# A change to a kernel

A Trainium2 kernel in raw Bass. Each change is traced through the code before it is run; then its result is given, and at the end why.

## The inputs

From the reference program:

~~~python
D_MODEL = 1024
BATCH = 1
SEQ = 256
DEPTH = 2
CHUNK = 64
Q_BLOCK = 128
N_MIXERS = 3
EPS = 1e-6
RET_HEADS = 4
RET_DK = D_MODEL
RET_DV = 2 * D_MODEL
RET_HK = RET_DK // RET_HEADS
RET_HV = RET_DV // RET_HEADS
RET_IN = 2 * RET_DK + 2 * RET_DV
ROPE_BASE = 10000.0
FOX_HEADS = 16
FOX_HD = 64
FOX_W = FOX_HEADS * FOX_HD
FOX_IN = 4 * FOX_W + FOX_HEADS
FOX_FORGET_BIAS = 2.0
GLA_HEADS = 4
GLA_DK = D_MODEL // 2
GLA_DV = D_MODEL
GLA_HK = GLA_DK // GLA_HEADS
GLA_HV = GLA_DV // GLA_HEADS
GLA_RANK = 16
GLA_TAU = 16.0
GLA_IN = 2 * GLA_DK + 2 * GLA_DV + GLA_RANK
MAX_POS_OFFSET = 100000
DEPTH_2 = 1
ATTN_WIDTH = D_MODEL // 2
ATTN_HEADS = 8
ATTN_HEAD_DIM = ATTN_WIDTH // ATTN_HEADS
DILATED_PAIRS = ((128, 1), (512, 4), (2048, 16))
ATTN_BLOCK = 128
ROPE_THETA = 10000.0
HGRN_WIDTH = D_MODEL - ATTN_WIDTH
HGRN_EXPAND = 128
HGRN_HEADS = HGRN_WIDTH // HGRN_EXPAND
HGRN_CHUNK = 16
MIX_WIDTH = ATTN_WIDTH + HGRN_WIDTH
NORM_EPS = 1e-6
_drawn_inputs = setup_inputs
def setup_inputs(seed=0):
    out = dict(first_inputs(seed))
    for name, value in second_inputs(seed + 1).items():
        if name != "x":
            out[name + "_2"] = value
    return out
def setup_inputs(seed=0):
    import zlib
    import numpy as np
    out = dict(_drawn_inputs(seed))
    spreads = {}
    factors = {'norm_g': 4.666,
     'fox_b_f': 3.889,
     'fox_q_gain': 8.0,
     'fox_k_gain': 8.0,
     'final_g': 4.754,
     'norm1_w_2': 4.29,
     'hgrn_norm_w_2': 6.869,
     'norm2_w_2': 4.286,
     'final_norm_w_2': 2.716}
    for name, (base, spread) in spreads.items():
        noise = np.random.default_rng([zlib.crc32(name.encode()), seed]).standard_normal(out[name].shape)
        drawn = base * np.exp(spread * noise) if base else spread * noise
        out[name] = __import__('jax').numpy.asarray(drawn.astype(out[name].dtype))
    for name, factor in factors.items():
        out[name] = (out[name] * factor).astype(out[name].dtype)
    return out
~~~

## The kernel

This version passes the check below. Parts that the changes do not touch are left out, as marked.

~~~python
from contextlib import ExitStack
import concourse.bass as bass
import numpy as np
from concourse import mybir
P = 128
D = 1024
S = 256
EPS = 1e-6
FF = 2816
NEG = -1.0e30
F32 = mybir.dt.float32
F32R = mybir.dt.float32r
# ... lines 13 to 21 left out
def constants():
    t = np.zeros((P, C_END), np.float32)
    i = np.arange(P)
    row, col = i[:, None], i[None, :]
# ... lines 26 to 51 left out
    for n in range(7):
        m = 1 << n
        t[:, C_LVL + 128 * (n + 1):C_LVL + 128 * (n + 2)] = (
            (row // (2 * m) == col // (2 * m)) & (row // m % 2 == 0) & (col // m % 2 == 1))
# ... lines 56 to 65 left out
    def wait_ge(self, sem, n):
        if n > self.passed.get(id(sem), 0):
            self.passed[id(sem)] = n
            self.eng.wait_ge(sem, n)
NR, NH, UW = 8, 3, 1024
def rows_of(W, c0, w, k0, nk):
    return W[k0 * P:(k0 + nk) * P, c0:c0 + w].rearrange("(k p) n -> p k n", p=P)
# ... lines 73 to 90 left out
    after = (-1, 0, 1, 2, 3, 6, 9, 13, 16, 18, 20, 23, 25, 27, 30, 32, 34, 35, 36, 38, 39, 40, 41, 42)
# ... lines 92 to 120 left out
SPLIT_ORDER = [0, 2, 1, 3, 4, 5, 6, 7, 8, 9, 10, 11]
SUMMED = [(0,), (1,), (2, 3), (4, 5), (6, 7)]
VECTOR_ROWS = [4, 4, 7, 7, 7]
def program(nc, x_in, c_in, pos_in, mod_w, mod_b, norm_g, ret_w_in, ret_w_out, fox_w_in, fox_b_f,
            fox_q_gain, fox_k_gain, fox_w_out, final_g, norm1_w, w_in2, lb_logits, hgrn_nw, w_out2,
            norm2_w, w_gate_up, w_down, final_nw, consts, out):
    with ExitStack() as ctx:
        def sb(name, shape, dt=F32):
            return ctx.enter_context(nc.sbuf_tensor(name, shape, dt))
        sig = Signals(lambda name: ctx.enter_context(nc.semaphore(name)))
# ... lines 131 to 133 left out
        ahi = sb("ahi", [P, 30, S], F32R)
        alo = sb("alo", [P, 30, S], F32R)
        x = sb("x", [P, 2, D])
        acc = sb("acc", [P, 3 * D])
        gate = sb("gate", [P, 2, D])
# ... lines 139 to 151 left out
        st = sb("st", [P, 80])
        arena = sb("arena", [P, 13888])
        rowc = sb("rowc", [8, P])
        n1f = sb("n1f", [P, 8])
# ... lines 156 to 166 left out
        T = [ctx.enter_context(nc.psum_tensor(f"T{i}", [P, 512], F32)) for i in range(4)]
        Z = G + T
# ... lines 169 to 171 left out
        def col(t, k):
            return t[:, k:k + 1]
        g_col = cols[:, 0:16].rearrange("p (a k) -> p a k", a=2)
        n1_col, n2_col, hn_col, lb_col = cols[:, 16:24], cols[:, 24:32], cols[:, 32:36], cols[:, 36:44]
# ... lines 176 to 183 left out
        def sums_of(k, a):
            return (G[a] if k == 0 else T[a] if k == 1 else T[2 + k % 2])[:, 256 + a:257 + a]
        stage0 = gate[:, 0, :].rearrange("p (z n) -> p z n", z=4)
        cs = gate[:, 1, 512:1024].rearrange("p (f m n) -> p f m n", f=2, m=2)
# ... lines 188 to 196 left out
        xn1 = acc[:, 0:2048].rearrange("p (m d) -> p m d", m=2)
# ... lines 198 to 208 left out
        f2 = arena[:, 4096:6144].rearrange("p (m d) -> p m d", m=2)
# ... lines 210 to 219 left out
        mix = xn1
        qA = gate[:, 1, :].rearrange("p (b n) -> p b n", b=4)
# ... lines 222 to 224 left out
        PTw = gate[:, 0, :].rearrange("p (r n) -> p r n", r=2)
# ... lines 226 to 244 left out
        bank_of = {}
# ... lines 246 to 253 left out
        def _(e):
# ... lines 255 to 258 left out
            ready = {}
            products_n = [0]
            def bank(name, sem, n, i=None):
                if i is None:
                    i = at[0] % 4
                    at[0] += 1
                if ring[i] is not None:
                    on_.wait_ge(*ring[i])
                ring[i] = (sem, n)
                bank_of[name] = i
                return T[i]
            def products(u, m, accs, a0, first, last):
# ... lines 271 to 274 left out
                for k in range(2):
                    kt = a0 + k
                    on_.wait_ge(*ready[kt, m])
                    ah, al = ahi[:, kt, m * P:(m + 1) * P], alo[:, kt, m * P:(m + 1) * P]
# ... lines 279 to 303 left out
            t = bank("c", sig["cact"], 1)
            e.transpose(t[:, 0:8], rowc[:, :], idf[0:8, 0:8]).then_inc(sig["c_turned"], 1)
            keep_warm(20)
            turns = [0]
# ... lines 308 to 320 stand in the diff
                transposes(T[2 + k % 2], [xn0[:, m, k * P:(k + 1) * P] for m in range(2)], "x0_turned")
            def own_rows(g, i, a):
                r0 = VECTOR_ROWS[g]
                for r in range(r0, 8):
# ... lines 325 to 333 left out
            def summed(k):
                for m in range(2):
                    ready[k, m] = (sig["x0"], k + 1)
# ... lines 337 to 354 left out
            def rows_unit(u, k, columns=(0, 1)):
                on_.wait_ge(sig["used"], item_of[u] + 1)
                on_.wait_ge(*ready[k, 0])
                j = u % NH
                for c in columns:
                    wh, wl = whi[:, j, c * 512:(c + 1) * 512], wlo[:, j, c * 512:(c + 1) * 512]
                    for m in range(2):
                        ah, al = ahi[:, k, m * P:(m + 1) * P], alo[:, k, m * P:(m + 1) * P]
# ... lines 363 to 369 left out
            def turn_rows():
                on_.wait_ge(sig["filled"], 1)
                on_.wait_ge(sig["rows_in"], 16 * 9)
                t = bank("rows", sig["rows_read"], 3)
# ... lines 374 to 398 left out
            def turn_qk(n):
                on_.wait_ge(sig["rope"], 4 * n + 4)
                t = bank(("qk", n), sig["qk"], n + 1)
                transposes(t, [qr[:, n % 2, i * P:(i + 1) * P] for i in range(4)], "qk_turned")
            def scores(h):
                on_.wait_ge(sig["qk"], 6 + 2 * (h // 2))
                t = bank(("scores", h), sig["ST"], h + 1)
# ... lines 406 to 423 left out
            def weigh(h):
                on_.wait_ge(sig["vh"], 2 * h + 2)
                on_.wait_ge(sig["ST"], h + 1)
                t = bank(("weigh", h, 0), sig["normed"], 2 * h + 1)
                e.matmul(t[:, :], ST[:, h, 0:128], vh[:, h % 2, 0, :], start=True, stop=True).then_inc(sig["weigh"], 1)
                t = bank(("weigh", h, 1), sig["normed"], 2 * h + 2)
# ... lines 430 to 432 left out
            def left(tiles, slot, sem, n, at_bank=None):
                on_.wait_ge(sig[sem], n)
                i = lefts[0] = lefts[0] + 1
                t = bank(("left", i), sig["left_lo"], i, at_bank)
                transposes(t, tiles, "left_turned")
                for k in range(2):
                    for m in range(2):
                        ready[slot + k, m] = (sig["left_lo"], i)
# ... lines 441 to 443 left out
            def after_ss(part):
                if part == 0:
                    on_.wait_ge(sig["used"], SS1 + 1)
                    bank("ss1", sig["mod1"], 2)
                t = T[bank_of["ss1"]]
# ... lines 449 to 452 left out
            def gate_rows(layer, item, sums):
                on_.wait_ge(sig["used"], item + 1)
                for n in range(2):
                    t = bank(("gate", layer, n), sig["gate"], 2 * layer + n + 1)
# ... lines 457 to 489 left out
            on_.wait_ge(sig["xn1"], 1)
            for k0 in (0, 4):
                x_turn(xn1, k0, 0)
            t = bank("warm", sig["warm"], 1)
# ... lines 494 to 496 left out
            for n, (k0, m) in zip((0, 1, 2, 3), ((0, 0), (4, 0), (0, 1), (4, 1))):
                x_ready(0, k0, m, n)
            def turn_heads(n):
                m = n % 2
                on_.wait_ge(sig["hd"], n + 1)
                t = bank(("heads", n), sig["heads"], n + 1)
                transposes(t, [hd[:, m, i * P:(i + 1) * P] for i in range(4)], "heads_turned")
            def cum_turn():
                on_.wait_ge(sig["cum_parts"], 6)
                on_.wait_ge(sig["masks"], 1)
                t = bank("cumT", sig["cumT"], 1)
# ... lines 508 to 510 left out
            def cumulate():
                on_.wait_ge(sig["log_f"], 2)
                on_.wait_ge(sig["small_in"], 64)
                t = bank("cum", sig["cum"], 1)
# ... lines 515 to 519 left out
            on_.wait_ge(sig["xn1"], 2)
            for k0 in (0, 4):
                x_turn(xn1, k0, 1)
# ... lines 523 to 530 left out
            t = bank("forget", sig["forget"], 1)
            nhi, nlo = ahi[:, 29, 0:P], ahi[:, 29, P:2 * P]
            for k in range(8):
                on_.wait_ge(*ready[k, 0])
                on_.wait_ge(*ready[k, 1])
                wh, wl = nhi[:, k * 16:(k + 1) * 16], nlo[:, k * 16:(k + 1) * 16]
                e.matmul(t[0:16, 0:S], wh, ahi[:, k, :], start=k == 0, stop=False)
                e.matmul(t[0:16, 0:S], wl, ahi[:, k, :], start=False, stop=False)
                d = e.matmul(t[0:16, 0:S], wh, alo[:, k, :], start=False, stop=k == 7)
            d.then_inc(sig["forget_pe"], 1)
            on_.wait_ge(sig["forget"], 1)
            t = bank("forget_t", sig["forget"], 2)
# ... lines 543 to 573 left out
            def logits(name, groups, g, q, k, off_mask, sums=False):
# ... lines 575 to 579 left out
                t = [bank((name, "logits", g + z), sig[f"{name}_exp"], g + z + 1, z) for z in range(2)]
                for z in range(2):
                    mask_first(t[z], m, off_mask)
                if sums:
                    for i in range(4):
                        for z in range(2):
                            r, h, j = slice(64 * z, 64 * z + 48), heads[z][i // (m + 1)], i % (m + 1)
                            e.matmul(t[z][:, i * P:(i + 1) * P], selb[r, h:h + 1].to_broadcast([48, P]), cumT[r, j * P:(j + 1) * P],
                                     start=False, stop=False)
                for a in range(n):
                    for z in range(2):
                        b, half = heads[z][a] // 2, slice(64 * z, 64 * z + 64)
# ... lines 592 to 594 left out
            def values(name, groups, g, PT, v):
                m, heads = groups[g]
                on_.wait_ge(sig[f"{name}_turned"], g + 1)
                t = bank((name, "values", g), sig[f"{name}_out"], 2 * g + 2, 3)
# ... lines 599 to 603 left out
            def flip(name, g, PB):
                on_.wait_ge(sig[f"{name}_exp"], g + 1)
                t = bank((name, "flip", g), sig[f"{name}_turned"], g + 1, 2)
# ... lines 607 to 629 left out
            for k in range(4):
# ... lines 631 to 634 left out
                elif k == 3:
                    gate_rows(1, GATE1, gate[:, 1, :])
# ... lines 637 to 679 left out
            for n, (k0, m) in zip((4, 5, 6, 7), ((0, 0), (0, 1), (4, 0), (4, 1))):
                x_ready(16, k0, m, n)
            def turn_four(name, n, src, sem, v):
                on_.wait_ge(sig[sem], v)
                t = bank((name, n), sig[name], n + 1)
                transposes(t, [src[:, i * P:(i + 1) * P] for i in range(4)], f"{name}_turned")
            def level(n):
# ... lines 687 to 690 left out
                if n == 8:
                    t = bank("level8", sig["far"], 1)
# ... lines 693 to 696 left out
                for m in range(2):
                    t = bank(("level", n, m), sig["near"], 2 * n + m + 1)
# ... lines 699 to 778 left out
                    left_mix(0, ("win_out", 8), 0)
            for m in range(2):
                freed(0, m, "sgb", m + 1)
            on_.wait_ge(sig["vb"], 2)
# ... lines 783 to 789 stand in the diff
                    if m == 0:
                        d = e.matmul(o, SH[:, 0, h, :], vv[:, 0, :], start=True, stop=True)
                    else:
                        e.matmul(o, SH[:, 1, h, :], vv[:, 0, :], start=True, stop=False)
                        d = e.matmul(o, SH[:, 2, h, :], vv[:, 1, :], start=False, stop=True)
                d.then_inc(sig["hg_values"], 1)
            for n in range(4):
# ... lines 797 to 801 left out
                elif n >= 2:
                    left_mix(2 * n, ("hg_norm", 7))
# ... lines 804 to 813 left out
            for n, (k0, m) in zip((8, 9, 10, 11), ((0, 0), (0, 1), (4, 0), (4, 1))):
                x_ready(22, k0, m, n)
# ... lines 816 to 853 left out
        def _(e):
# ... lines 855 to 864 left out
            def stt(o, a, s, b, op0, op1, name):
                e.scalar_tensor_tensor(out=o, in0=a, scalar=s, in1=b, op0=op0, op1=op1).then_inc(sig[name], 1)
# ... lines 867 to 870 left out
            def item():
# ... lines 872 to 875 left out
                if it[0] == "f":
                    on_.wait_ge(sig["narrow_hi"], 1)
                    tt(ahi[:, 29, P:2 * P], raw_tile(n), ahi[:, 29, 0:P].bitcast(F32), ALU.subtract, "used")
                    return
                if it[0] == "w":
                    j = unit_of[n] % NH
                    on_.wait_ge(sig["hi"], unit_of[n] + 1)
                    tt(wlo[:, j, :], raw_tile(n), whi[:, j, :].bitcast(F32), ALU.subtract, "used")
# ... lines 884 to 886 left out
                o = acc[:, c0:c0 + D] if kind != (1, True) else gate[:, 1, :]
# ... lines 888 to 891 left out
                stt(o, raw_tile(n), col(cact, k), o, ALU.mult, ALU.add, "used")
# ... lines 893 to 900 left out
            def mod_sums(g, r0, r1):
# ... lines 902 to 904 left out
                for r in range(r0, r1):
# ... lines 906 to 911 left out
                    if r == 0:
                        ts(o, a, col(cact, 0), None, ALU.mult, None, "mod_sum")
                    else:
                        stt(o, a, col(cact, r), o, ALU.mult, ALU.add, "macc" if last else "mod_sum")
# ... lines 916 to 920 left out
            def x0_low(k):
                on_.wait_ge(sig["h_hi"], k + 1)
                tt(alo[:, k, :], stage0[:, k % 4, :], ahi[:, k, :].bitcast(F32), ALU.subtract, "x0")
# ... lines 924 to 929 left out
            t = T[bank_of["rows"]]
# ... lines 931 to 938 left out
            tt(n1f[:, :], t[:, 70:78], n1_col, ALU.mult, "rows_read")
# ... lines 940 to 956 left out
            tt(lbs[:, 0, :], lb_col[:, 0:4], lb_col[:, 4:8], ALU.subtract, "rows_read")
            def x_split(n, slot, k0, m, stage):
                p = SPLIT_ORDER.index(n)
                ms = slice(m * P, m * P + P)
                for z in range(2):
                    on_.wait_ge(sig["x_act"], 2 * p + z + 1)
                    copy(ahi[:, slot + k0 + 2 * z:slot + k0 + 2 * z + 2, ms], stage[:, (2 * p + z) % 4, :, :], "x_split")
                for z in range(2):
# ... lines 965 to 970 stand in the diff
                on_.wait_ge(sig["sincos"], 2)
                on_.wait_ge(sig["rope"], 4 * n)
                A = rot[:, 0, :].rearrange("p (b n) -> p b n", n=P)
# ... lines 974 to 982 left out
                tt(o[:, :, 0, :], A4[:, :, 0, :], B4[:, :, 1, :], ALU.subtract, "rope")
                tt(o[:, :, 1, :], B4[:, :, 0, :], A4[:, :, 1, :], ALU.add, "rope")
            def angles(part):
                BIG, PI = 12582912.0, 3.1415925
                if part == 0:
# ... lines 988 to 996 left out
                    ts(tmp_k, tmp_k, BIG, None, ALU.subtract, None, "angle")
                elif part == 1:
                    for i, step in enumerate((6.28125, 1014 * 2.0 ** -19, 2 * np.pi - 6.28125 - 1014 * 2.0 ** -19)):
                        on_.wait_ge(sig["angle"], 4 + i)
                        stt(tmp_r, tmp_k, -step, tmp_r, ALU.mult, ALU.add, "angle")
                else:
# ... lines 1003 to 1005 left out
                    stt(tmp_k, tmp_r, np.pi / 2, tmp_k, ALU.add, ALU.add, "angle")
# ... lines 1007 to 1009 left out
            def scored(h):
                on_.wait_ge(sig["dec_in"], 16)
                on_.wait_ge(sig["scores"], h + 1)
                tt(ST[:, h, :], T[bank_of["scores", h]][:, 0:384], dec[:, h, :], ALU.mult, "ST")
# ... lines 1014 to 1026 left out
            def weighed(h):
                on_.wait_ge(sig["normed"], 2 * h)
                for m in range(2):
                    t = T[bank_of["weigh", h, m]]
# ... lines 1031 to 1039 left out
                for m in range(2):
# ... lines 1041 to 1044 left out
                    stt(st[:, 2 + m:3 + m], mv[:, 0:1], -1.0, mv[:, 1:2], ALU.mult, ALU.mult, "weigh_dve")
            lefts = [0]
            def left_low(slot):
                i = lefts[0] = lefts[0] + 1
                t2 = T[bank_of["left", i]][:, :].rearrange("p (k n) -> p k n", k=2)
                on_.wait_ge(sig["left_hi"], i)
                tt(alo[:, slot:slot + 2, :], t2, ahi[:, slot:slot + 2, :].bitcast(F32), ALU.subtract, "left_lo")
            def after_ss():
                on_.wait_ge(sig["cols1"], 1)
                t = T[bank_of["ss1"]]
                copy(AB[:, 1, 8:16], t[:, 0:8], "mod1")
                stt(AB[:, 1, 0:8], t[:, 8:16], 1.0, g_col[:, 1, :], ALU.add, ALU.mult, "mod1")
# ... lines 1057 to 1073 left out
            def add_gated(i, c, m, b, layer, res, same):
                cs_ = slice(512 * c, 512 * c + 512)
# ... lines 1076 to 1078 left out
                on_.wait_ge(sig["gate"], 2 * layer + 2)
                tt(y, G[2 * c + m][:, :], gate[:, layer, cs_], ALU.mult, f"res{b}")
                on_.wait_ge(sig[f"res{b}"], 2 * i + 1)
                tt(x[:, m, cs_], x[:, m, cs_], y, ALU.add, f"res{b}")
# ... lines 1083 to 1103 left out
            ts(xn1[:, 0, :], x[:, 0, :], col(st, 72), None, ALU.mult, None, "xn1")
# ... lines 1105 to 1107 left out
            x_split(0, 0, 0, 0, stage1)
# ... lines 1109 to 1111 left out
            ts(xn1[:, 1, :], x[:, 1, :], col(st, 73), None, ALU.mult, None, "xn1")
            ring_to(u + 1)
            x_split(2, 0, 0, 1, stage1)
            x_split(1, 0, 4, 0, stage1)
            x_split(3, 0, 4, 1, stage1)
# ... lines 1117 to 1124 left out
            def cum_parts():
# ... lines 1126 to 1129 left out
                ts(n, T[bank_of["cum"]][:, 0:32], -1.0, None, ALU.mult, None, "cum")
# ... lines 1131 to 1133 left out
                tt(by_m[0], by_m[3], part[0], ALU.subtract, "cum_parts")
# ... lines 1135 to 1137 left out
                tt(by_m[1], by_m[0], part[1], ALU.subtract, "cum_parts")
# ... lines 1139 to 1149 left out
            for c in range(4):
# ... lines 1151 to 1157 left out
                if c == 0:
                    on_.wait_ge(sig["forget_pe"], 1)
                    copy(zT, T[bank_of["forget"]][0:16, 0:S], "forget")
# ... lines 1161 to 1163 left out
                if c == 0:
                    on_.wait_ge(sig["forget_pe"], 2)
                    on_.wait_ge(sig["small_in"], 64)
                    tt(fz[:, 0, :].rearrange("p (m n) -> p m n", m=2), T[bank_of["forget_t"]][:, 0:32].rearrange("p (m n) -> p m n", m=2),
                       bc(bf[:, None, :], P, 2, 16), ALU.add, "forget")
                    on_.wait_ge(sig["forget"], 2)
                    stt(fz[:, 1, :], fz[:, 0, :], -1.0, fz[:, 0, :], ALU.mult, ALU.max, "log_f")
                    on_.wait_ge(sig["log_act"], 2)
                    stt(fz[:, 2, :], fz[:, 0, :], 0.0, fz[:, 1, :], ALU.min, ALU.subtract, "log_f")
            def attention(name, groups, PT, out_heads):
                windowed = name == "win"
                def logits(g):
                    n, r = len(groups[g][1]), g % 2
                    t = T[bank_of[name, "logits", g]]
# ... lines 1178 to 1180 left out
                def flip(g):
                    m = groups[g][0]
                    t, o = T[bank_of[name, "flip", g]], PT[:, g % 2, :]
# ... lines 1184 to 1193 left out
                def weighted(g):
                    m, heads = groups[g]
                    n, rs = len(heads), st[:, 52:56]
                    o4 = T[bank_of[name, "values", g]][:, 0:65 * n].rearrange("p (h n) -> p h n", h=n)
# ... lines 1198 to 1232 left out
            for n in range(4):
                ring_to(u + 2)
                u += 1
                if n == 0:
                    gated_fox(1)
# ... lines 1238 to 1251 stand in the diff
            u += 4
            def norm_f():
                v, r1, r2, w = (st[:, z:z + 2] for z in (72, 74, 76, 78))
                sx, sf = (st[:, z:z + 4].rearrange("p (m c) -> p m c", c=2) for z in (64, 68))
                on_.wait_ge(sig["sq1"], 4)
                on_.wait_ge(sig["sf1"], 4)
# ... lines 1258 to 1264 left out
                stt(r2, v, EPS, w, ALU.mult, ALU.add, "norm_f")
# ... lines 1266 to 1269 left out
            def put_h(m):
                on_.wait_ge(sig["norm_f"], 6)
                on_.wait_ge(sig["mix_in"], 32)
                on_.wait_ge(sig["x_turned"], 8)
                stt(x[:, m, :], x[:, m, :], col(st, 74 + m), fg, ALU.mult, ALU.mult, "h")
            def to_tok(name, b):
                for m in range(2):
# ... lines 1277 to 1279 left out
                    ts(tok[:, m, :], G[2 * b + m][:, :], col(st, 76 + m), None, ALU.mult, None, f"{name}_tok")
# ... lines 1281 to 1287 left out
            def level(n):
                if n == 8:
                    return
                for m in range(2):
                    t = T[bank_of["level", n, m]]
# ... lines 1293 to 1324 left out
            def rope_win(c, b):
                for m in range(2):
# ... lines 1327 to 1331 left out
                    stt(A, s, col(st, 76 + m), bc(csb[:, 0, m, None, :], P, 16, 32), ALU.mult, ALU.mult, "win_rope")
                    stt(B, s, col(st, 76 + m), bc(csb[:, 1, m, None, :], P, 16, 32), ALU.mult, ALU.mult, "win_rope")
# ... lines 1334 to 1337 left out
                    on_.wait_ge(sig["wqk_turned"], n - 1)
                    tt(o[:, :, 0, :], A4[:, :, 0, :], B4[:, :, 1, :], ALU.subtract, "win_rope")
                    tt(o[:, :, 1, :], B4[:, :, 0, :], A4[:, :, 1, :], ALU.add, "win_rope")
            for k in range(4):
# ... lines 1342 to 1349 stand in the diff
                on_.wait_ge(sig["res1"], 2 * k + 2)
                tt(f2[:, m, cs_], x[:, m, cs_], fg[:, cs_], ALU.mult, "f_prod")
            for k in range(4):
                ring_to(u + 2)
# ... lines 1354 to 1403 left out
            e.tensor_reduce(s8, TM[0].rearrange("p (h n) -> p h n", h=8), AX.X, ALU.add).then_inc(sig["hg_norm"], 1)
            on_.wait_ge(sig["hg_norm"], 1)
            root(s8, s8, P, "hg_norm", 0, "hg_norm_act", 1)
            on_.wait_ge(sig["hg_norm"], 3)
            for m in range(2):
                t = T[bank_of["hg_values", m]]
                tt(mix[:, m, 512:1024].rearrange("p (h n) -> p h n", h=4), t[:, :].rearrange("p (h n) -> p h n", h=4),
                   bc(s8[:, 4 * m:4 * m + 4, None], P, 4, P), ALU.mult, "hg_norm")
            def left_low_scaled(slot, k):
                i = lefts[0] = lefts[0] + 1
                t = T[bank_of["left", i]]
                on_.wait_ge(sig["left_hi"], i)
                for n in range(2):
                    d = e.scalar_tensor_tensor(out=alo[:, slot + n, :], in0=t[:, n * S:(n + 1) * S], scalar=col(hn_col, k + n),
                                               in1=ahi[:, slot + n, :].bitcast(F32), op0=ALU.mult, op1=ALU.subtract)
                d.then_inc(sig["left_lo"], 1)
            for n in range(4):
# ... lines 1421 to 1424 left out
                elif n == 1:
                    on_.wait_ge(sig["sgb"], 2)
                    for m in range(2):
                        on_.wait_ge(sig["hg_norm"], 4 + m)
                        tt(mix[:, m, 512:1024], mix[:, m, 512:1024], sgb[:, m, :], ALU.mult, "hg_norm")
                else:
                    left_low_scaled(2 * n, 2 * n - 4)
            def add_plain(c, m, b):
                cs_ = slice(512 * c, 512 * c + 512)
                on_.wait_ge(sig["g"], done_at[u_out[c], m])
                on_.wait_ge(sig["h"], 2)
                tt(x[:, m, cs_], G[2 * c + m][:, :], x[:, m, cs_], ALU.add, f"res{b}")
            u_out = {0: u + 1, 1: u + 3}
            ring_to(u + 2)
            ring_to(u + 3)
# ... lines 1440 to 1447 stand in the diff
            u += 4
            def hidden(c, w, ups, first):
                for m in range(2):
                    on_.wait_ge(sig["silu"], 2 * c + m + 1)
                    on_.wait_ge(sig["left_turned"], left_of_hid(c - 2))
                    stt(hid[:, c % 2, m, 0:w], ups[m][:, first:first + w], col(st, 72 + m), sgt[:, c % 2, m, 0:w],
# ... lines 1454 to 1456 left out
                return base + 2 * c + 2 if c >= 0 else 0
            for c in range(6):
                for k in range(4):
# ... lines 1460 to 1467 stand in the diff
                        on_.wait_ge(sig["sq2"], 4)
                        tt(r, sx[:, :, 0], sx[:, :, 1], ALU.add, "rms2")
                        on_.wait_ge(sig["rms2"], 1)
# ... lines 1471 to 1494 left out
            for m in range(2):
# ... lines 1496 to 1500 left out
                for c in range(2):
                    cs_ = slice(512 * c, 512 * c + 512)
                    stt(xn1[:, m, cs_], x[:, m, cs_], col(st, 72 + m), fn[:, cs_], ALU.mult, ALU.mult, "out")
        @block.scalar
        def _(e):
            on_ = Once(e)
            def act(o, a, f, name=None, scale=1.0, bias=0.0, accum=None):
                if accum is not None:
                    d = e.activation(o, a, f, scale=scale, bias=bias, accum_out=accum)
                elif f == ACT.Copy:
                    d = e.activation(o, a, f, scale=scale)
                else:
                    d = e.activation(o, a, f, scale=scale, bias=bias)
                if name:
                    d.then_inc(sig[name], 1)
            done = [0]
            def ring_to(u):
                while done[0] <= item_of[u]:
# ... lines 1519 to 1523 left out
                    if items[n][0] == "f":
                        act(ahi[:, 29, 0:P], raw_tile(n), ACT.Copy, "narrow_hi")
# ... lines 1526 to 1529 left out
                    act(whi[:, v % NH, :], raw_tile(n), ACT.Copy, "hi")
            def x_act(n, stage, k0, f, scale, shift=None):
                p = SPLIT_ORDER.index(n)
                t = T[bank_of["x", n]]
                on_.wait_ge(sig["x_turned"], n + 1)
                for z in range(2):
                    on_.wait_ge(sig["x_split"], 4 * (p - 2) + 3 + z)
                    for i in range(2):
# ... lines 1538 to 1543 stand in the diff
            lefts = [0]
            def left_high(slot):
                i = lefts[0] = lefts[0] + 1
                on_.wait_ge(sig["left_turned"], i)
                act(ahi[:, slot:slot + 2, :], T[bank_of["left", i]][:, :].rearrange("p (k n) -> p k n", k=2), ACT.Copy, "left_hi")
# ... lines 1549 to 1551 left out
            act(cact[:, :], T[bank_of["c"]][:, 0:8], ACT.Silu, "cact")
            for m in range(2):
                on_.wait_ge(sig[f"x_in{m}"], 16)
                act(xn0[:, m, :], x[:, m, :], ACT.Square, "sq", accum=st[:, m:m + 1])
            on_.wait_ge(sig["rms"], 1)
            act(st[:, 0:2], st[:, 0:2], ACT.Sqrt, "rms_act")
            def normal(k0):
                on_.wait_ge(sig["rms"], 2)
                for m in range(2):
                    act(xn0[:, m, k0 * P:(k0 + 4) * P], x[:, m, k0 * P:(k0 + 4) * P], ACT.Copy, "xn", scale=col(st, m))
            def x0_high(k):
# ... lines 1563 to 1565 left out
                act(stage0[:, k % 4, :], T[2 + k % 2][:, 0:256], ACT.Identity, "h_in", scale=col(AB[:, 0, :], k), bias=col(AB[:, 0, :], 8 + k))
                on_.wait_ge(sig["h_in"], k + 1)
                act(ahi[:, k, :], stage0[:, k % 4, :], ACT.Copy, "h_hi")
# ... lines 1569 to 1580 left out
            def mod_scale(layer):
                return lambda k: col(AB[:, layer, :], k)
            def mod_shift(layer):
                return lambda k: col(AB[:, layer, :], 8 + k)
            stage1 = acc[:, 2048:3072].rearrange("p (z n s) -> p z n s", z=4, n=2)
            def values_of(h, c, b):
                on_.wait_ge(sig["g"], c)
                on_.wait_ge(sig["weigh"], 2 * h - 2)
                for m in range(2):
                    act(vh[:, h % 2, m, :], G[2 * b + m][:, :], ACT.Copy, "vh")
# ... lines 1591 to 1598 left out
            gates_of(0, T[0:2])
            ring_to(14)
            e.dma_start(dec, consts[:, C_DEC:C_DEC + 1536].rearrange("p (h n) -> p h n", h=4)).then_inc(sig["dec_in"], 16)
            def turned_qk(n):
# ... lines 1603 to 1606 left out
                act(o[:, 4 * (c % 2):4 * (c % 2) + 4, m * P:(m + 1) * P], T[bank_of["qk", n]][:, :].rearrange("p (b n) -> p b n", b=4),
                    ACT.Copy, "qk")
            u = 12
            for c in range(4):
                for k in range(4):
# ... lines 1612 to 1615 left out
                    elif c == 0 and k == 2:
                        on_.wait_ge(sig["rows_read"], 4)
                        act(lbs[:, 1, :], lbs[:, 0, :], ACT.Sigmoid, "lb", scale=-1.0)
# ... lines 1619 to 1629 left out
            def normalise(h):
                for m in range(2):
                    on_.wait_ge(sig["weigh_dve"], 10 * h + 8 + 2 * m)
                    on_.wait_ge(sig["left_turned"], 2 * h - 2)
                    act(on[:, h % 2, m, :], T[bank_of["weigh", h, m]][:, :], ACT.Identity, "normed",
                        scale=st[:, 21 + 2 * m:22 + 2 * m], bias=st[:, 2 + m:3 + m])
# ... lines 1636 to 1653 left out
            def gate_copies(layer):
                for n in range(2):
                    on_.wait_ge(sig["gate_rows"], 2 * layer + n + 1)
                    act(gate[:, layer, 512 * n:512 * n + 512], T[bank_of["gate", layer, n]][:, :], ACT.Copy, "gate")
            def square(c, m, b, n):
                cs_ = slice(512 * c, 512 * c + 512)
                on_.wait_ge(sig[f"res{b}"], n)
                act(xn1[:, m, cs_], x[:, m, cs_], ACT.Square, f"sq{b}", accum=st[:, 64 + 2 * m + c:65 + 2 * m + c])
# ... lines 1662 to 1680 left out
            x_act(0, stage1, 0, ACT.Identity, mod_scale(1), mod_shift(1))
# ... lines 1682 to 1685 left out
            x_act(2, stage1, 0, ACT.Identity, mod_scale(1), mod_shift(1))
            x_act(1, stage1, 4, ACT.Identity, mod_scale(1), mod_shift(1))
            x_act(3, stage1, 4, ACT.Identity, mod_scale(1), mod_shift(1))
            def heads(n):
# ... lines 1690 to 1692 left out
                act((qF, kF)[c // 2][:, 4 * (c % 2):4 * (c % 2) + 4, m * P:(m + 1) * P],
                    T[bank_of["heads", n]][:, :].rearrange("p (b n) -> p b n", b=4), ACT.Copy, "heads", scale=gains[:, c // 2:c // 2 + 1])
            u += 2
            for c in range(4):
                for k in range(4):
# ... lines 1698 to 1701 left out
                    if c == 1 and k == 3:
# ... lines 1703 to 1705 left out
                        act(cumT[0:112, :], T[bank_of["cumT"]][0:112, 0:S], ACT.Copy, "cumT")
# ... lines 1707 to 1709 left out
                for m in range(2):
                    on_.wait_ge(sig["head_rms"], 4 * c + m - 3)
                    act(PBf[:, m, :], G[2 * (c % 2) + m][:, :], ACT.Square, "head_sq")
                on_.wait_ge(sig["head_rms"], 4 * c + 3)
                act(st[:, 24:40], st[:, 24:40], ACT.Sqrt, "head_act")
                if c == 0:
                    on_.wait_ge(sig["log_f"], 1)
                    act(fz[:, 1, :], fz[:, 1, :], ACT.Exp, "log_act", scale=-1.0)
                    on_.wait_ge(sig["log_act"], 1)
                    act(fz[:, 1, :], fz[:, 1, :], ACT.Ln, "log_act", bias=ones[:, 0:1])
            def weights_of(name, groups, PB, steps):
                for what, g in steps:
# ... lines 1722 to 1725 left out
                    t = T[bank_of[name, "logits", g]]
                    on_.wait_ge(sig[f"{name}_max"], g + 1)
                    on_.wait_ge(sig[f"{name}_flip"], g - 1)
                    for k in range(n):
                        act(PB[:, r, k * nk:(k + 1) * nk], t[:, k * nk:(k + 1) * nk], ACT.Exp,
                            f"{name}_exp" if k == n - 1 else None, bias=col(st, 44 + 4 * r + k))
# ... lines 1732 to 1740 left out
            def fox_va(c, b):
                on_.wait_ge(sig["g"], done_at[u - 1, 1])
                on_.wait_ge(sig["v_one"], 1)
                for m in range(2):
                    act(va[:, m, 8 * c:8 * c + 8, 0:64], G[2 * b + m][:, :].rearrange("p (h n) -> p h n", h=8), ACT.Copy, "va")
            def fox_silu(c, b):
                on_.wait_ge(sig["g"], done_at[u - 1, 1])
                on_.wait_ge(sig["x_split"], 16)
# ... lines 1749 to 1769 left out
            for n in range(4):
                ring_to(u + 2)
                u += 1
# ... lines 1773 to 1783 stand in the diff
                m = 1 << (n - 1)
                qn, qi = (n + 1) % 2, n % 2
                kn, ki = n % 2, (n - 1) % 2
# ... lines 1787 to 1791 left out
                act(q4[qn][:, :, 0, :], q4[qi][:, :, 0, :], ACT.Copy, "hg_act")
                act(k4[kn][:, :, 1, :], k4[ki][:, :, 1, :], ACT.Copy, "hg_act")
            def from_four(name, n, o, f, scale=1.0):
                on_.wait_ge(sig[f"{name}_turned"], n + 1)
                act(o, T[bank_of[name, n]][:, :].rearrange("p (h n) -> p h n", h=4), f, name, scale=scale)
# ... lines 1797 to 1806 stand in the diff
                    ring_to(u + 2)
                    u += 1
# ... lines 1809 to 1817 stand in the diff
                if k == 0:
                    on_.wait_ge(sig["norm_f"], 3)
                    act(st[:, 74:76], st[:, 72:74], ACT.Sqrt, "norm_f_act")
                    on_.wait_ge(sig["norm_f"], 5)
# ... lines 1822 to 1851 left out
            for m in range(2):
                act(vaw[:, m, :, 0:64], G[m][:, :].rearrange("p (h n) -> p h n", h=8), ACT.Copy, "vaw", scale=col(st, 76 + m))
            steps = attention_steps(len(WIN))
            for k in range(4):
                ring_to(u + 2)
                u += 1
                if k == 0:
                    on_.wait_ge(sig["level"], 17)
                    act(SH[:, 1, :, :], T[bank_of["level8"]][:, :].rearrange("p (h n) -> p h n", h=4), ACT.Copy, "far")
                weights_of("win", WIN, PBw, steps[k])
            on_.wait_ge(sig["g"], done_at[u - 1, 1])
            for m in range(2):
                act(vb[:, m, :], G[2 + m][:, :], ACT.Copy, "vb", scale=col(st, 76 + m))
# ... lines 1865 to 1872 left out
            for m in range(2):
                act(sgb[:, m, :], G[m][:, :], ACT.Silu, "sgb", scale=col(st, 76 + m))
            for m in range(2):
                on_.wait_ge(sig["hg_values"], m + 1)
                act(TM[0][:, 512 * m:512 * m + 512], T[bank_of["hg_values", m]][:, :], ACT.Square, "hg_sq")
            on_.wait_ge(sig["hg_norm"], 2)
            act(st[:, 56:64], st[:, 56:64], ACT.Sqrt, "hg_norm_act")
            def left_high_scaled(slot, k):
                i = lefts[0] = lefts[0] + 1
                t = T[bank_of["left", i]]
                on_.wait_ge(sig["left_turned"], i)
                for n in range(2):
                    act(ahi[:, slot + n, :], t[:, n * S:(n + 1) * S], ACT.Copy, "left_hi" if n else None, scale=col(hn_col, k + n))
            for n in range(4):
                ring_to(u + 2)
                u += 1
                if n == 0:
                    left_high(2)
                elif n >= 2:
# ... lines 1892 to 1899 stand in the diff
            on_.wait_ge(sig["h"], 2)
            e.dma_start(fn, final_nw.rearrange("(a n) -> a n", a=1).partition_broadcast(P).rearrange("p a n -> p (a n)")).then_inc(sig["fn_in"], 16)
            for c in range(6):
                for k in range(4):
# ... lines 1904 to 1911 stand in the diff
                            square(k, m, 2, 2 * k + m + 1)
                    if c == 0 and k == 2:
                        on_.wait_ge(sig["rms2"], 2)
                        act(st[:, 72:74], st[:, 72:74], ACT.Sqrt, "rms2_act")
# ... lines 1916 to 1921 left out
                for m in range(2):
                    act(sgt[:, c % 2, m, 0:w], G[m][:, 0:w], ACT.Silu, "silu", scale=col(st, 72 + m))
# ... lines 1924 to 1941 left out
            e.dma_start(out_v[:, 0, 512:1024], xn1[:, 0, 512:1024]).then_inc(sig["stored"], 16)
            root(1, 3, 5)
            on_.wait_ge(sig["out"], 4)
            e.dma_start(out_v[:, 1, 512:1024], xn1[:, 1, 512:1024]).then_inc(sig["stored"], 16)
        @block.gpsimd
        def _(e):
# ... lines 1948 to 1980 left out
            fill(gate[:, 1, :], 0.0, "acc_zero")
            on_.wait_ge(sig["acc_zero"], 2)
            e.dma_start(gate[0:1, 1, :], mod_b[1:2, 2 * D:3 * D]).then_inc(sig["acc_in"], 16)
# ... lines 1984 to 1994 left out
        def _(e):
# ... lines 1996 to 2016 left out
            e.dma_start(out_v[:, 0, 0:512], xn1[:, 0, 0:512]).then_inc(sig["stored"], 16)
            on_.wait_ge(sig["out"], 3)
            e.dma_start(out_v[:, 1, 0:512], xn1[:, 1, 0:512]).then_inc(sig["stored"], 16)
# ... lines 2020 to 2039 left out
~~~

## The check

Each version is built for the chip and then run in the instruction-level simulator with its race detector on. The run must end, and the outputs must be finite and agree with the reference within bounds. A version can fail by a data race, a semaphore race, a deadlock, NaN or inf, wrong values, a read of memory that it has not written, or a refusal by the build. The simulator fills memory that was never written with NaN and refuses most reads of bytes that still belong to an earlier tile.

## Change 1, to the kernel above

~~~diff
--- before.py
+++ after.py
@@ -308,13 +308,13 @@
             def x_turn(src, k0, m):
                 n = turns[0]
                 turns[0] += 1
-                t = bank(("x", n), sig["x_act"], 2 * SPLIT_ORDER.index(n) + 2)
+                p = SPLIT_ORDER.index(n)
+                t = bank(("x", n), *((sig["x_act"], 2 * p + 2) if n < 4 else (sig["x_split"], 4 * p + 4)))
                 transposes(t, [src[:, m, k * P:(k + 1) * P] for k in range(k0, k0 + 4)], "x_turned")
             def x_ready(slot, k0, m, n):
                 p = SPLIT_ORDER.index(n)
-                for z in range(2):
-                    for k in range(2):
-                        ready[slot + k0 + 2 * z + k, m] = (sig["x_split"], 4 * p + 3 + z)
+                for k in range(4):
+                    ready[slot + k0 + k, m] = (sig["x_split"], 4 * p + (3 + k // 2 if n < 4 else 1 + k))
             def turn_x0(k):
                 on_.wait_ge(sig["xn"], 2 if k < 4 else 4)
                 on_.wait_ge(sig["h_in"], k - 1)
@@ -783,7 +783,7 @@
             on_.wait_ge(sig["near"], 16)
             on_.wait_ge(sig["far"], 1)
             for m in range(2):
-                t = bank(("hg_values", m), sig["hg_norm"], 4 + m)
+                t = bank(("hg_values", m), sig["hg_norm"], 4 + m, 1 + m)
                 for h in range(4):
                     vv = vb[:, :, h * P:(h + 1) * P]
                     o = t[:, h * P:(h + 1) * P]
@@ -965,6 +965,13 @@
                     b = slot + k0 + 2 * z
                     on_.wait_ge(sig["x_split"], 4 * p + 1 + z)
                     tt(alo[:, b:b + 2, ms], stage[:, (2 * p + z) % 4, :, :], ahi[:, b:b + 2, ms].bitcast(F32), ALU.subtract, "x_split")
+            def x_low(n, slot, k0, m, scale):
+                p = SPLIT_ORDER.index(n)
+                t, ms = T[bank_of["x", n]], slice(m * P, m * P + P)
+                on_.wait_ge(sig["x_act"], 2 * p + 2)
+                for k in range(4):
+                    b = slot + k0 + k
+                    stt(alo[:, b, ms], t[:, k * P:(k + 1) * P], scale(k0 + k), ahi[:, b, ms].bitcast(F32), ALU.mult, ALU.subtract, "x_split")
             stage1 = acc[:, 2048:3072].rearrange("p (z n s) -> p z n s", z=4, n=2)
             def rope(n, src):
                 m = n % 2
@@ -1238,14 +1245,13 @@
                 elif n < 3:
                     left_low(10 + 2 * n)
             u_out = {0: u + 1, 1: u + 3}
-            stage2 = gate[:, 0, :].rearrange("p (z n s) -> p z n s", z=4, n=2)
             ring_to(u + 2)
             ring_to(u + 3)
             add_gated(0, 0, 0, 1, 1, sgf, -1)
             add_gated(1, 0, 1, 1, 1, sgf, -1)
             ring_to(u + 4)
-            x_split(4, 16, 0, 0, stage2)
-            x_split(5, 16, 0, 1, stage2)
+            x_low(4, 16, 0, 0, lambda k: col(n1f, k))
+            x_low(5, 16, 0, 1, lambda k: col(n1f, k))
             ring_to(u + 5)
             add_gated(2, 1, 0, 1, 1, sgf, 0)
             add_gated(3, 1, 1, 1, 1, sgf, 1)
@@ -1342,8 +1348,8 @@
                 ring_to(u + 2)
                 u += 1
                 if k == 0:
-                    x_split(6, 16, 4, 0, stage2)
-                    x_split(7, 16, 4, 1, stage2)
+                    x_low(6, 16, 4, 0, lambda k: col(n1f, k))
+                    x_low(7, 16, 4, 1, lambda k: col(n1f, k))
                 c, m = k // 2, k % 2
                 cs_ = slice(512 * c, 512 * c + 512)
                 on_.wait_ge(sig["mix_in"], 32)
@@ -1440,8 +1446,8 @@
             add_plain(0, 0, 2)
             add_plain(0, 1, 2)
             ring_to(u + 4)
-            x_split(8, 22, 0, 0, stage2)
-            x_split(9, 22, 0, 1, stage2)
+            x_low(8, 22, 0, 0, lambda k: col(n2_col, k))
+            x_low(9, 22, 0, 1, lambda k: col(n2_col, k))
             ring_to(u + 5)
             add_plain(1, 0, 2)
             add_plain(1, 1, 2)
@@ -1460,8 +1466,8 @@
                     ring_to(u + 2)
                     u += 1
                     if c == 0 and k == 0:
-                        x_split(10, 22, 4, 0, stage2)
-                        x_split(11, 22, 4, 1, stage2)
+                        x_low(10, 22, 4, 0, lambda k: col(n2_col, k))
+                        x_low(11, 22, 4, 1, lambda k: col(n2_col, k))
                     if c == 0 and k == 2:
                         r = st[:, 72:74]
                         sx = st[:, 64:68].rearrange("p (m c) -> p m c", c=2)
@@ -1538,6 +1544,12 @@
                         k = 2 * z + i
                         act(stage[:, (2 * p + z) % 4, i, :], t[:, k * P:(k + 1) * P], f, "x_act" if i else None,
                             scale=scale(k0 + k), bias=shift(k0 + k) if shift else 0.0)
+            def x_high(n, slot, k0, m, scale):
+                p = SPLIT_ORDER.index(n)
+                t, ms = T[bank_of["x", n]], slice(m * P, m * P + P)
+                on_.wait_ge(sig["x_turned"], n + 1)
+                for k in range(4):
+                    act(ahi[:, slot + k0 + k, ms], t[:, k * P:(k + 1) * P], ACT.Copy, "x_act" if k % 2 else None, scale=scale(k0 + k))
             def sqrt_table():
                 on_.wait_ge(sig["filled"], 2)
                 act(spare[:, 0:1], ones[:, 0:1], ACT.Sqrt)
@@ -1773,11 +1785,10 @@
                 if n in (1, 2):
                     left_high(10 + 2 * n)
             sqrt_table()
-            stage2 = gate[:, 0, :].rearrange("p (z n s) -> p z n s", z=4, n=2)
             ring_to(u + 4)
             on_.wait_ge(sig["rows_read"], 3)
-            x_act(4, stage2, 0, ACT.Copy, lambda k: col(n1f, k))
-            x_act(5, stage2, 0, ACT.Copy, lambda k: col(n1f, k))
+            x_high(4, 16, 0, 0, lambda k: col(n1f, k))
+            x_high(5, 16, 0, 1, lambda k: col(n1f, k))
             ring_to(u + 5)
             u += 4
             def unchanged(n):
@@ -1797,10 +1808,16 @@
             def turned_win(n):
                 m = n % 2
                 from_four("wqk", n, (qA, kA)[n // 2][:, :, m * P:(m + 1) * P], ACT.Copy, (0.125, 1.0)[n // 2])
+            def square_f(k):
+                c, m = k // 2, k % 2
+                cs_ = slice(512 * c, 512 * c + 512)
+                on_.wait_ge(sig["f_prod"], k + 1)
+                on_.wait_ge(sig["sq1"], k + 1)
+                act(xn1[:, m, cs_], f2[:, m, cs_], ACT.Square, "sf1", accum=st[:, 68 + 2 * m + c:69 + 2 * m + c])
             ring_to(u + 2)
             u += 1
-            x_act(6, stage2, 4, ACT.Copy, lambda k: col(n1f, k))
-            x_act(7, stage2, 4, ACT.Copy, lambda k: col(n1f, k))
+            x_high(6, 16, 4, 0, lambda k: col(n1f, k))
+            x_high(7, 16, 4, 1, lambda k: col(n1f, k))
             on_.wait_ge(sig["left_turned"], 12)
             for k in range(4):
                 if k:
@@ -1809,9 +1826,9 @@
                 c, m = k // 2, k % 2
                 cs_ = slice(512 * c, 512 * c + 512)
                 square(c, m, 1, 2 * k + 2)
-                on_.wait_ge(sig["f_prod"], k + 1)
-                on_.wait_ge(sig["sq1"], k + 1)
-                act(xn1[:, m, cs_], f2[:, m, cs_], ACT.Square, "sf1", accum=st[:, 68 + 2 * m + c:69 + 2 * m + c])
+                if k:
+                    square_f(k - 1)
+            square_f(3)
             for k in range(4):
                 ring_to(u + 2)
                 u += 1
@@ -1892,8 +1909,8 @@
                     left_high_scaled(2 * n, 2 * n - 4)
             sqrt_table()
             ring_to(u + 4)
-            x_act(8, stage2, 0, ACT.Copy, lambda k: col(n2_col, k))
-            x_act(9, stage2, 0, ACT.Copy, lambda k: col(n2_col, k))
+            x_high(8, 22, 0, 0, lambda k: col(n2_col, k))
+            x_high(9, 22, 0, 1, lambda k: col(n2_col, k))
             ring_to(u + 5)
             u += 4
             on_.wait_ge(sig["win_flip"], len(WIN))
@@ -1904,8 +1921,8 @@
                     ring_to(u + 2)
                     u += 1
                     if c == 0 and k == 0:
-                        x_act(10, stage2, 4, ACT.Copy, lambda k: col(n2_col, k))
-                        x_act(11, stage2, 4, ACT.Copy, lambda k: col(n2_col, k))
+                        x_high(10, 22, 4, 0, lambda k: col(n2_col, k))
+                        x_high(11, 22, 4, 1, lambda k: col(n2_col, k))
                         on_.wait_ge(sig["left_turned"], 16)
                     if c == 0 and k < 2:
                         for m in range(2):
~~~

### Trace

1. The hunks, in order.
- `x_turn`, `x_ready` (TensorE): for n ≥ 4 the bank is released by `x_split` 4p+4, and `ready` becomes 4p+1+k.
- `hg_values`: banks pinned to T[1], T[2].
- New `x_low` (VectorE): reads T, `ahi` and a scale column, writes `alo`, increments `x_split`.
- New `x_high` (ScalarE): reads T, writes `ahi`, increments `x_act`.
- ScalarE: `stage2` removed, `x_act(4..7)` replaced, `square_f` delayed by one trip.
- ScalarE: `x_act(8..11)` replaced.

2. Counts. For n ≥ 4, p = n. `x_high` increments at k = 1, 3: two per n, so `x_act` is 8 after n = 0..3, 10 after n = 4, 16 after n = 7, 24 after n = 11, each 2p+2. `x_low` increments four times per n: `x_split` goes 16→20 for n = 4, 28→32 for n = 7, 44→48 for n = 11, each ending at 4p+4. `ready[16+k, 0]` is 17+k, the k-th `stt` of n = 4; `ready[26+k, 1]` is 45+k for n = 11. The pairs (k0, m) agree with the `zip` lines: 4→(0,0), 5→(0,1), 6→(4,0), 7→(4,1). `fox_silu`'s wait on `x_split` 16 concerns n < 4 and is untouched. Each semaphore keeps one incrementing engine.

3. Values and operands. `x_high` writes `ahi` = round(t·scale), `x_low` writes t·scale − `ahi`, the same split as before. The form copies `left_high_scaled` and `left_low_scaled`: one PSUM tensor input, one SBUF tensor input, a [128,1] fp32 scalar, [128,128] operands from partition 0. The Trainium skill, "PSUM — Partial Sum Buffer", allows VectorE one tensor input from PSUM, and that limit holds. `n1f` is written by VectorE under `rows_read`; ScalarE waits for `rows_read` 3 before `x_high(4)`, and `x_low(4)` waits for `x_act` 10 after it, so the new VectorE read is ordered.

4. Can two engines meet in the bank of `("x", n)`? ScalarE waits `x_turned` n+1. VectorE waits `x_act` 2p+2, the increment on the last of ScalarE's four reads. TensorE reuses the bank after `x_split` 4p+4, VectorE's last read. The three accesses follow one another.

5. Can the later release deadlock? The bank of n = 4 now needs VectorE to reach `x_low(4)`. Previously `ready` already made TensorE wait for VectorE at the same program position (`x_split` 19, 20). `x_high` has dropped a wait and added none. A cycle needs TensorE to re-enter the bank before producing something VectorE awaits ahead of `x_low`; VectorE's preceding lines are `add_gated` and `ring_to`. The order of TensorE's calls around `x_turn` 4..11 is left out, so no cycle is shown by the printed lines.

6. Waits that went with the removed calls. `x_act(n)` held `on_.wait_ge(sig["x_split"], 4 * (p - 2) + 3 + z)`, guarding the stage slot. The stage is gone for n ≥ 4; the wait also ordered ScalarE behind VectorE, but only up to n−2. `x_split` held its wait on `x_act` and a same-engine wait between `ahi` and `alo`; `x_low` keeps the first, and `ahi` now comes from ScalarE under it. With `stage2` gone, `gate[:, 0, :]` loses a writer. Its next users, `PTw` among them, follow with fewer conflicts.

7. The writer of `ahi[:, 16:24]` and `ahi[:, 22:30]` moves from VectorE to ScalarE. Are earlier readers finished? For n = 4 the transposes signal `x_turned` 5. The Trainium skill, "TensorE: Matmul & The Clock Gate", states that matmuls start and finish in program order, so every matmul issued before that transpose has read its operands. The last earlier use of slots 16..19 belongs to the first layer, before the forget and attention phases. The printed `left_high(10 + 2 * n)` writes slots 12..15, below 16.

For n = 8, 9 the slots are 22..25, and 22, 23 were written by `x_high(6)`, `x_high(7)` and read by `x_low(6)`, `x_low(7)` and the `w_in2` products. `x_turned` 9 follows `add_plain`, which VectorE runs after `x_low(7)` and which waits on `g` from the output projection. Those readers are complete.

For n = 10, 11 the slots are 26..29. Slot 29 held `nhi`, `nlo`, read by the forget matmuls and written by VectorE's `"f"` item, both a layer earlier and chained through `forget_pe` and later TensorE signals. The output projection reads slots 0..7 (`left_mix(0, ...)`, `left_high(2)`, `2 * n` for n = 2, 3), disjoint from 22..29.

8. `hg_values` in T[1], T[2]. `bank` still waits on `ring[i]` and stores the new release. The last holder of T[1] is an odd `win` logits group (`z` = 1), released by `win_exp`; T[2] is a `win` flip, released by `win_turned`, unless a rotating name came later, in which case `ring[i]` holds that name. The other rotating readers nearby are `near` 16 and `far` 1, both waited for just above. The pinned calls skip `at[0] += 1`, shifting later rotation by two banks. `left_mix(0, ..., 0)` sits in T[0]. The next left turn may land on T[1] or T[2] and wait for `hg_norm` 4 or 5; VectorE gives those in the `for m` loop before its `for n in range(4)` loop, needing only `hg_values`, `hg_sq` and the root. ScalarE's square of the bank precedes VectorE's read through `hg_norm` 1..3. Banks reach readers through `bank_of`, filled while TensorE's program is traced. Any direct users of T after this point would be in lines left out.

9. `square_f`. The old order was sq0, sf0, sq1, sf1, sq2, sf2, sq3, sf3. The new order is sq0, sq1, sf0, sq2, sf1, sq3, sf2, sf3. Both sq k and sf k write `xn1[:, m, cs_]`; `square_f(k)` waits `sq1` k+1, which closes that write after write. Neighbours touch other regions: sq1 is (c 0, m 1), sf0 is (c 0, m 0). Accumulators stay at 64+2m+c and 68+2m+c. `sf1` still totals 4, matching `norm_f`. `square_f(k - 1)` now follows the next `ring_to`; `f_prod` k comes from VectorE's trip k−1, which needs only units ScalarE has already issued. The closure takes `k` as a parameter, so loop names do not leak. `left_turned` 12 still precedes all eight writes.

10. Weighing. No printed line shows a fault. Counts agree, operands are legal, SBUF does not grow. The riskiest new access is ScalarE's write of `ahi` slots 22, 23 in `x_high(8)` and `x_high(9)`, closed by `on_.wait_ge(sig["x_turned"], n + 1)`, with the shared bank closed by `on_.wait_ge(sig["x_act"], 2 * p + 2)`. What remains open lies in omitted lines: the shifted bank rotation against direct T users, a possible race, and the later bank release, a possible deadlock. The forecast is a pass.

Verdict before the run: it passes the check (chance of passing: 77 in 100).

### Result

The version passed the check. It also gave the right result on a Trainium2 chip.

## Why change 1 passed

A near version failed with a data race:

~~~text
PsumBankConflict: PSUM bank conflict (core 0): DVE READ(T2) and the earlier Activation READ(T2) both use PSUM bank 6, partitions 0-31, and nothing orders them: the earlier instruction is Activation instruction #284 and engine DVE is only synchronized with Activation instructions through #282.
Prior Instruction I-6175 : ACT Activation out=[dt.float32r@ahi_set+4864:[[7680, 128], [1, 128]]] in=[dt.float32@T2_set+384:[[512, 128], [1, 128]], 0, dt.float32@n1f_set+3:[[8, 128], [1, 1]], 0] func=ActivationFunctionType.Copy  update:S[x_act]++1
[cut]
~~~

From that version to this one:

~~~diff
--- before.py
+++ after.py
@@ -969,6 +969,6 @@
                 p = SPLIT_ORDER.index(n)
                 t, ms = T[bank_of["x", n]], slice(m * P, m * P + P)
+                on_.wait_ge(sig["x_act"], 2 * p + 2)
                 for k in range(4):
-                    on_.wait_ge(sig["x_act"], 2 * p + k // 2 + 1)
                     b = slot + k0 + k
                     stt(alo[:, b, ms], t[:, k * P:(k + 1) * P], scale(k0 + k), ahi[:, b, ms].bitcast(F32), ALU.mult, ALU.subtract, "x_split")
~~~

The riskiest place is the PSUM bank of `("x", n)`, which now has two readers on different engines: ScalarE in `x_high`, VectorE in `x_low`. The Trainium skill, "PSUM — Partial Sum Buffer", states that two engines on one bank and quadrant collide, read against read and at disjoint columns included.

`x_high` increments `x_act` at k = 1 and k = 3, so 2p+2 arrives only with ScalarE's last read. `on_.wait_ge(sig["x_act"], 2 * p + 2)` ahead of the loop puts all four `stt` after it. TensorE re-enters the bank at `x_split` 4p+4.

The near version waited for `2 * p + k // 2 + 1`. For n = 4, p = 4, k = 0 that is 9, given after ScalarE's k = 1 read. The `ahi` operand was ready, but the reads of k = 2 and 3 in the same bank were still unordered. The message fits: the prior instruction reads `T2_set+384` (3·128), scales by `n1f_set+3`, writes `ahi_set+4864` (19·256, slot 19, m = 0) and increments `x_act`: k = 3 of `x_high(4, ...)`, Activation #284. DVE is synchronized through #282, two instructions earlier, k = 1. The DVE instruction is cut; it is likely the first `stt` of `x_low(4, ...)`. The near version on a chip: not run.

The trace in hindsight. Step 4 decided it: it set the wait on `x_act` 2p+2 against the last of ScalarE's four reads, the line the near version lacked. The counts of step 2 recount correctly: `x_act` 10, 16, 24; `x_split` 20, 32, 48. One detail of step 7 is false: VectorE's `"f"` item writes only `nlo`; `nhi` is written by ScalarE in `act(ahi[:, 29, 0:P], raw_tile(n), ACT.Copy, "narrow_hi")`, and the `"f"` item reads it. 

Steps 5 and 8 rested on left-out lines (TensorE's order around `x_turn`, direct users of T after the shifted rotation); the pass settles both: no deadlock, no race reported. Step 7 rested on left-out lines for the earlier users of slots 16..19, for the slots `left_mix` fills, and for `x_turn` 8 following `add_plain`. Step 6's remark on later users of `gate[:, 0, :]` was a guess.

To carry over. When a change makes ScalarE and VectorE read the same PSUM bank and quadrant, check that the second engine is synchronized with the first engine through its last read of that bank, not merely through the writes of the SBUF columns it consumes.
